# A change to a kernel

A Trainium2 kernel in raw Bass. Each change is traced through the code before it is run; then its result is given, and at the end why.

## The inputs

From the reference program:

~~~python
D_MODEL = 1024
BATCH = 1
SEQ = 256
DEPTH = 2
D_MIX = D_MODEL
HG_WIDTH = D_MIX // 2
HG_HEAD_DIM = 128
HG_HEADS = HG_WIDTH // HG_HEAD_DIM
HG_CHUNK = 64
NSA_WIDTH = D_MIX - HG_WIDTH
NSA_HEAD_DIM = 64
NSA_HEADS = NSA_WIDTH // NSA_HEAD_DIM
NSA_KV_GROUPS = 2
NSA_HPG = NSA_HEADS // NSA_KV_GROUPS
CMP_BLOCK = 32
CMP_STRIDE = 16
CMP_HIDDEN = 128
SLC_BLOCK = 64
SLC_TOPK = 16
SLC_LOCAL = 2
WINDOW = 512
Q_BLOCK = 64
N_BUCKETS = 32
MAX_DISTANCE = 128
D_FF = ((8 * D_MODEL // 3 + 255) // 256) * 256
ALPHA = (2.0 * DEPTH) ** 0.25
BETA = (8.0 * DEPTH) ** -0.25
KV_W = NSA_KV_GROUPS * NSA_HEAD_DIM
SPLIT_SIZES = (HG_WIDTH, HG_WIDTH, HG_WIDTH, HG_WIDTH, NSA_WIDTH, KV_W, KV_W, KV_W, KV_W, KV_W, KV_W, 3 * NSA_HEADS)
D_IN = sum(SPLIT_SIZES)
NEG = -1e30
BIG = 1e9
PLE_DIM = 256
Q_BLOCK_2 = 128
EPS = 1e-6
MLA_HEADS = 8
MLA_Q_RANK = 256
MLA_KV_RANK = 128
MLA_NOPE = 64
MLA_ROPE = 32
MLA_V = 64
ROPE_THETA = 10000.0
DIFF_HEADS = 4
DIFF_QK = 64
DIFF_V = 128
def setup_inputs(seed=0):
    out = dict(first_inputs(seed))
    for name, value in second_inputs(seed + 1).items():
        if name != "x":
            out[name + "_2"] = value
    return out
def setup_inputs(seed=0):
    import zlib
    import numpy as np
    out = dict(_drawn_inputs(seed))
    spreads = {}
    factors = {'hg_lb_param': 3.218,
     'hg_norm_w': 8.0,
     'cmp_pos_k': 8.0,
     'cmp_pos_v': 8.0,
     'rel_bias': 6.722,
     'g_q_lora_2': 8.0,
     'g_kv_lora_2': 7.511,
     'g_mla_q_2': 8.0,
     'g_mla_k_2': 8.0,
     'lam_q2_2': 6.424,
     'lam_k2_2': 3.379,
     'g_win_q_2': 7.715,
     'g_win_k_2': 8.0,
     'conv_b_2': 4.36,
     'g_ple_in_2': 5.563}
    for name, (base, spread) in spreads.items():
        noise = np.random.default_rng([zlib.crc32(name.encode()), seed]).standard_normal(out[name].shape)
        drawn = base * np.exp(spread * noise) if base else spread * noise
        out[name] = jnp.asarray(drawn.astype(out[name].dtype))
    for name, factor in factors.items():
        out[name] = (out[name] * factor).astype(out[name].dtype)
    return out
~~~

## The kernel

This version passes the check below. Parts that the changes do not touch are left out, as marked.

~~~python
from contextlib import ExitStack
import numpy as np
import concourse.bass as bass
from concourse import mybir
F32 = mybir.dt.float32
F32R = mybir.dt.float32r
ACT = mybir.ActivationFunctionType
ALU = mybir.AluOpType
AX = mybir.AxisListType
P = 128
S = 256
T = S // P
D = 1024
KT = D // P
# ... lines 15 to 21 left out
RING = 7
# ... lines 23 to 42 left out
def ffn_order():
    order = []
    for i in range(FT):
        order += [f"gate{i}", f"up{i}"]
# ... lines 47 to 50 left out
def ffn_order1():
    order = [f"first_gate{n}" for n in range(4)] + [f"first_up{n}" for n in range(4)]
    for i in range(FIRST, FT):
        order += [f"gate{i}", f"up{i}", f"down{i - TAIL}"]
# ... lines 55 to 57 left out
UNITS2 = ([f"c{k}" for k in range(4)] + [f"dq{k}" for k in range(4)] + [f"dk{k}" for k in range(4)]
          + [f"dv{k}" for k in range(4)] + ["uq0", "uq1", "ukv"] + [f"sq{k}" for k in range(4)]
          + [f"skv{k}" for k in range(4)] + [f"gl{i}" for i in range(24)] + [f"br{i}" for i in range(12)]
# ... lines 61 to 65 left out
def banks1(layer):
# ... lines 67 to 113 left out
    work("yt00", "yt01", "yt10", "yt11", "gu4", "ht0", "ht1", *[f"gu{i}" for i in range(FIRST + 1, FT)])
    out.extend([("first_gate0", 0), ("first_gate1", 2), ("first_up0", 1), ("first_up1", 3), ("down0", 0), ("down1", 2)])
    return out
def banks2():
# ... lines 118 to 131 left out
    for i in range(ITEMS + 2):
# ... lines 133 to 144 left out
        if i < 24:
            work(f"gl{i}")
# ... lines 147 to 149 left out
    work("yt00", "yt01", "yt10", "yt11", *[f"gu{i}" for i in range(FT)])
# ... lines 151 to 161 left out
    def __init__(self, sem, per_layer, before=0):
        self.sem, self.per, self.before = sem, per_layer, before
# ... lines 164 to 180 left out
    def bank(self, at, name):
        return self.use[at.index][name][0]
# ... lines 183 to 190 left out
    def fills(self, at, name):
        return self.full_sem[self.bank(at, name)], 1
# ... lines 193 to 208 left out
    mla_roped=(0, 1), od_squared=(0, 1), od_rstd=(0, 1), sink_in=(0, 1), sink_exp=(0, 1), o3_ready=(0, 1),
    gate_sig=(0, 8), merge_ready=(0, 8), merge_hi=(0, 8), merge_lo=(0, 8), conv_ready=(0, 22),
    ple_sig=(0, 4), ple_done=(0, 4),
)
LO = [("dve", 0, 5), ("dve", 1, 5), ("pool", 0, 2), ("dve", 2, 5), ("dve", 3, 5), ("pool", 1, 2), ("dve", 4, 5)]
MASK_AT = [128 + sum(P // s for s in LEVELS[:n]) for n in range(len(LEVELS) - 1)] + [0]
CONSTS = dict(ident=(0, 128), valid=(254, 32), own_head=(286, 8))
N_CONST = 294
PARAM1 = dict(lbp=(0, 8), layer=(8, 1), gnorm=(9, 1), pos=(10, 32), w2k=(42, 64), w2v=(106, 64))
N_PARAM1 = 170
PARAM2 = dict(g_lora=(0, 3), g_dq=(3, 1), g_dk=(4, 1), g_sq=(5, 1), g_sk=(6, 1), g_do=(7, 1), conv=(8, 66),
              conv_b=(74, 22), g_mla=(96, 192), sink=(288, 8), lam_q=(296, 128), lam_k=(424, 128), lam_init=(552, 2))
N_PARAM2 = 554
def program(nc, stream, x_in, consts_in, onehot_in, rb_in, flip_in, param1_in, rows1_in,
            pos_in, freq_in, band_in, param2_in, rows2_in, pe_in, out):
    ctx = ExitStack()
    base_units = [0, L * N1]
    n_units = [N1, N2]
    total_units = L * (N1 + N2)
    with ctx:
        top = [nc.sbuf_base + (-nc.sbuf_base) % 32]
        def sb(name, shape, dtype=F32, at=None):
            size = 4 * int(np.prod(shape[1:]))
            if at is None:
                at = top[0]
                top[0] += size + (-size) % 32
            assert at + size <= nc.sbuf_usable_end, (name, at + size)
            return nc.alloc_sbuf_tensor_at(name, shape, dtype, offset=at)
        def sem(name):
            return ctx.enter_context(nc.semaphore(name))
        bank = [ctx.enter_context(nc.psum_tensor(f"bank{b}", [P, 512], F32)) for b in range(8)]
        raw = sb("raw", [P, RING, UNIT])
# ... lines 241 to 248 stand in the diff
        eps5 = sb("eps5", [P, 1])
# ... lines 250 to 257 stand in the diff
        param2 = sb("param2", [P, N_PARAM2])
        arena = top[0]
        param1 = sb("param1", [P, N_PARAM1])
        rows_at = top[0]
        rows1 = sb("rows1", [P, 2, D])
        bias = sb("bias", [P, NH, 384])
        bias_c = sb("bias_c", [P, T, NH, 16])
        one = 4 * D
        hgrn = top[0]
        hq = sb("hq", [P, HD, S])
        log_f = sb("log_f", [P, HD, S])
        hk = sb("hk", [P, HD, S])
        hv = sb("hv", [P, T, 512])
        hg = sb("hg", [P, HD, S])
        t1 = sb("t1", [P, HD, S])
        t2 = sb("t2", [P, HD, S])
        am = sb("am", [P, 2, 512])
        nq_at = top[0]
# ... lines 276 to 307 left out
        top1 = top[0]
# ... lines 309 to 311 left out
        top[0] = arena
        e = sb("e", [P, T, D])
        top[0] += 4 * (N_PARAM1 + -N_PARAM1 % 8)
        gain = sb("gain", [P, D])
        y_at = top[0]
        y = sb("y", [P, T, D])
        top[0] = y_at
        o3 = sb("o3", [P, T, 3 * 512])
        gl_at = top[0]
        gl = sb("gl", [P, 24, S])
        z_at = top[0]
        z2 = sb("z2", [P, 4, 512])
        sq2 = sb("sq2", [P, T, 512])
        pt_at = top[0]
        p_t2 = sb("p_t2", [P, 2, 512])
        dv_at = top[0]
# ... lines 328 to 380 left out
        banks = Banks([sem(f"bank_full{b}") for b in range(8)], [sem(f"bank_free{b}") for b in range(8)],
                      [banks1(l) for l in range(L)] + [banks2() for l in range(L)])
        raw_full = [sem(f"raw_full{i}") for i in range(RING)]
# ... lines 384 to 386 left out
        before = dict(unit_begun=RING, x_ready=4, lo_dve=RING - 2, lo_pool=3)
# ... lines 388 to 390 left out
        unit_begun = Count(sem("unit_begun"), (N1, N2), RING)
        hi_done = Count(sem("hi_done"), (N1, N2))
        lo_dve = Count(sem("lo_dve"), (N1 // RING * 5, N2 // RING * 5), 5)
        lo_pool = Count(sem("lo_pool"), (N1 // RING * 2, N2 // RING * 2), 2)
# ... lines 395 to 440 left out
        def read_p2(eng, at, i):
# ... lines 442 to 444 left out
            target, source = p_t2[:, i % 2, :], bank[banks.bank(at, f"p{i}")][:]
            if i % 2:
                ins = eng.tensor_copy(target, source)
            else:
                ins = eng.activation(target, source, ACT.Copy)
            ins.then_inc(*banks.frees(at, f"p{i}"))
        def read_mt(eng, at, n):
            eng.wait_ge(*banks.full(at, f"mt{n}"))
            target = (mq_t if n < 4 else mk_t)[:, 2 * (n % 4):2 * (n % 4) + 2, :]
            source = bank[banks.bank(at, f"mt{n}")][0:96, :].rearrange("p (k s) -> p k s", s=S)
            if n % 2:
                ins = eng.tensor_copy(target, source)
            else:
                ins = eng.activation(target, source, ACT.Copy)
# ... lines 459 to 462 left out
        def lo_taken(at, u):
            engine, rank, per_round = LO[u % RING]
            count = lo_pool if engine == "pool" else lo_dve
            return count(at, u // RING * per_round + rank + 1)
# ... lines 467 to 480 left out
        def _(sp):
# ... lines 482 to 487 left out
            for i in range(RING):
                stream_unit(slice(i, i + 1), i)
# ... lines 490 to 506 left out
            with sp.Fori(1, (total_units + RING) // RING) as r:
                for i in range(RING):
                    engine, rank, per_round = LO[i]
                    sp.wait_ge((lo_pool if engine == "pool" else lo_dve).sem, r * per_round + (rank + 1))
                    stream_unit(bass.ds(r * RING + i, 1), i)
# ... lines 512 to 516 left out
        class Splitter:
            def __init__(self, eng, part):
                self.eng, self.part = eng, part
            def start(self, at):
                self.at, self.next = at, RING - 1 if at.index else 0
            def upto(self, end):
                for u in range(self.next, end):
                    i = u % RING
                    if self.part == "hi":
                        self.eng.wait_ge(*unit_landed(self.at, u))
                        self.eng.wait_ge(*unit_begun(self.at, u - RING + 2))
                        self.eng.activation(w_hi[:, i, :], raw[:, i, :], ACT.Copy).then_inc(hi_done.sem, 1)
                    elif LO[i][0] == self.part:
                        self.eng.wait_ge(*hi_done(self.at, u + 1))
                        self.eng.tensor_tensor(w_lo[:, i, :], raw[:, i, :], w_hi[:, i, :].bitcast(F32),
# ... lines 532 to 534 left out
            def ahead(self, u):
                self.upto(u + RING)
        def unit_landed(at, u):
            rounds = base_units[at.block] // RING + u // RING + 1
            return raw_full[u % RING], at.reg * (16 * (n_units[at.block] // RING)) + 16 * rounds
        @block.tensor
        def _(pe):
            def use_unit(at, u):
                pe.wait_ge(*lo_taken(at, u))
            def feature_major(at, u, target, hi, lo, kts, begin=True, w0=0, k0=0, rounded=None, split=None):
                if begin:
                    use_unit(at, u)
                i = u % RING
                for n in range(0, kts, 4):
                    if rounded:
                        rounded(n // 4)
                    for k, (a, b) in enumerate(((w_hi, hi), (w_lo, hi), (w_hi, lo))):
                        if k == 2 and split:
                            split(n // 4)
                        for kt in range(n, n + 4):
                            mm = pe.matmul(target, a[:, i, w0 + kt * P:w0 + (kt + 1) * P], b[:, k0 + kt, :],
                                           start=kt + k == 0, stop=k == 2 and kt == kts - 1)
# ... lines 557 to 562 stand in the diff
                i, ends, begun = u % RING, [], not begins
                for t in tiles:
                    for k, (a, b) in enumerate(((hi, w_hi), (hi, w_lo), (lo, w_hi))):
                        if k == 2 and split:
                            split()
                        for j in range(kts):
                            for (target, c0, cn) in targets[t]:
                                mm = pe.matmul(target, a[:, kt0 + j, t * P:(t + 1) * P],
                                               b[:, i, j * width + c0:j * width + c0 + cn],
                                               start=first and j + k == 0,
                                               stop=last and j == kts - 1 and k == 2)
                                if not begun:
                                    mm.then_inc(unit_begun.sem, 1)
                                    begun = True
                    ends.append(mm)
                return ends
            def token_split(at, units, t, targets, hi, lo, kt0, kts, width, first, last, rounded=None, split=None):
                for n, u in enumerate(units):
                    if rounded:
                        rounded(n)
                    ends = token_major(at, u, targets, hi, lo, kt0 + n * kts, kts, width,
# ... lines 584 to 599 left out
                        mm = pe.transpose(b[:, k * S + t * P:k * S + (t + 1) * P], source(k, t), ident)
                mm.then_inc(*banks.fills(at, name))
            def wide(b0):
                return [[(bank[b0 + 2 * t + h][:], h * 512, 512) for h in range(2)] for t in range(T)]
            def tile_parts(at, name, t, first):
                return (lambda h: pe.wait_ge(*x_hi(at, first + 2 * t + h + 1)),
                        lambda h: pe.wait_ge(*banks.read(at, f"{name}{t}{h}")))
            def feed_forward(at, uid, hidden_hi, hidden_lo, yt_first):
                def rounded(h):
                    for t in range(T):
                        tile_parts(at, "yt", t, yt_first)[0](h)
                def split(h):
                    for t in range(T):
                        tile_parts(at, "yt", t, yt_first)[1](h)
                for i in range(FT):
                    name = f"gu{i}"
                    pe.wait_ge(*banks.free(at, name))
# ... lines 617 to 623 stand in the diff
                        if k == 0:
                            pe.wait_ge(*banks.free(at, "down0"))
                            pe.wait_ge(*banks.free(at, "down1"))
                        pe.wait_ge(*c["h_hi"](at, k + 1))
                        token_major(at, uid[f"down{k}"], wide(0), hidden_hi, hidden_lo, k % TAIL, 1, D, k == 0, False,
                                    split=lambda: pe.wait_ge(*c["h_lo"](at, k + 1)))
                assert (FT - TAIL) % TAIL == 2
                last_down(at, uid, hidden_hi, hidden_lo)
            def last_down(at, uid, hidden_hi, hidden_lo):
                for t in range(T):
                    for n, k in enumerate(range(FT - TAIL, FT)):
                        pe.wait_ge(*c["h_hi"](at, k + 1))
                        ends = token_major(at, uid[f"down{k}"], wide(0), hidden_hi, hidden_lo, k % TAIL, 1, D, False,
                                           k == FT - 1, [t], (n == 0) == (t == 0),
                                           lambda: pe.wait_ge(*c["h_lo"](at, k + 1)))
                    ends[0].then_inc(*banks.fills(at, f"down{t}"))
            def first_block(at):
                uid = place(UNITS1)
                if at.index == 0:
                    pe.wait_ge(ident_in_sem, 16)
                for t in range(T):
                    tile_turned(at, "xt", t, x, lambda h: pe.wait_ge(*x_ready(at, 2 * t + h - 3)))
                    if at.index == 0 and t == 0:
                        pe.wait_ge(small_in, 32)
                        pe.wait_ge(*banks.free(at, "rev"))
                        pe.matmul(bank[banks.bank(at, "rev")][0:8, 0:384], rb[:], onehot[:], start=True, stop=True
                                  ).then_inc(*banks.fills(at, "rev"))
                    if t == 0:
                        pe.wait_ge(*banks.free(at, "hi"))
                    rounded, split = tile_parts(at, "xt", t, 0)
                    end = token_split(at, [uid[f"hi{k}"] for k in range(4)], t,
                                      [[(bank[tt][:], 0, 512)] for tt in range(T)], x_t_hi, x_t_lo, 0, 2, 512,
                                      True, True, lambda n: rounded(n // 2), lambda n: split(n // 2))
                end.then_inc(*banks.fills(at, "hi"))
# ... lines 658 to 664 stand in the diff
                    pe.wait_ge(flip_in_sem, 16)
                    pe.wait_ge(bias_loaded, 32)
                    flat = bias_r[:].rearrange("p h n -> p (h n)")
                    for n in range(6):
                        pe.wait_ge(*banks.free(at, f"flip{n}"))
                        pe.matmul(bank[banks.bank(at, f"flip{n}")][:], flip[:], flat[:, 512 * n:512 * n + 512],
                                  start=True, stop=True).then_inc(*banks.fills(at, f"flip{n}"))
                def hidden(kv, half):
                    name = f"hid{'kv'[kv]}"
                    if half == 0:
                        pe.wait_ge(*banks.free(at, name))
                        pe.wait_ge(*c["blocks_lo"](at, 1))
                    b = bank[banks.bank(at, name)]
                    u = uid[f"w1{'kv'[kv]}{half}"]
                    use_unit(at, u)
                    for j in range(8):
                        w = slice(j * P, (j + 1) * P)
                        for k, a in enumerate((w_hi, w_lo)):
                            mm = pe.matmul(b[:, 0:64], a[:, u % RING, w],
                                           blocks_hl[:, kv, half * 8 + j].rearrange("p two n -> p (two n)"),
                                           start=half + j + k == 0, stop=half == 1 and j == 7 and k == 1)
                            if j + k == 0:
                                mm.then_inc(unit_begun.sem, 1)
                    if half == 1:
                        mm.then_inc(*banks.fills(at, name))
                def values(k):
                    if k == 0:
                        pe.wait_ge(*banks.free(at, "vv"))
                    ends = token_major(at, uid[f"vv{k}"], [[(bank[2 + t][:, 0:280], 0, 280)] for t in range(T)],
                                       x_t_hi, x_t_lo, 3 * k, 3 if k < 2 else 2, 280, k == 0, k == 2)
# ... lines 695 to 751 left out
                def nsa_scores(k):
# ... lines 753 to 760 left out
                    for t, (c0, c1) in enumerate(((0, P), (P, 384))):
                        for g in range(2):
                            name, half = f"s{2 * k + g}", slice(64 * g, 64 * g + 64)
# ... lines 764 to 774 left out
                def nsa_weigh(i):
# ... lines 776 to 786 left out
                    o = slice(h * 64, h * 64 + 64)
# ... lines 788 to 910 left out
                token_major(at, uid["wo7"], wide(0), n_t_hi, n_t_lo, 3, 1, D, False, False)
                for t in range(T):
                    token_split(at, [uid[f"wo{k}"] for k in range(4)], t, wide(0), o_t_hi, o_t_lo, 0, 1, D, False, True,
                                lambda n: pe.wait_ge(*c["ho_hi"](at, n // 2 + 1)),
                                lambda n: pe.wait_ge(*c["ho_lo"](at, n // 2 + 1))).then_inc(*banks.fills(at, f"mix{t}"))
                for t in range(T):
                    tile_turned(at, "yt", t, x, lambda h: pe.wait_ge(*x_ready(at, 2 * t + h + 1)))
                    rounded, split = tile_parts(at, "yt", t, 6)
                    pe.wait_ge(*banks.free(at, f"first_gate{t}"))
                    token_split(at, [uid[f"first_gate{n}"] for n in range(4)], t,
                                [[(bank[2 * tt][:], 0, 512)] for tt in range(T)], x_t_hi, x_t_lo, 0, 2, 512, True, True,
                                lambda n: rounded(n // 2), lambda n: split(n // 2)
                                ).then_inc(*banks.fills(at, f"first_gate{t}"))
                for t in range(T):
                    pe.wait_ge(*banks.free(at, f"first_up{t}"))
                    token_split(at, [uid[f"first_up{n}"] for n in range(4)], t,
                                [[(bank[2 * tt + 1][:], 0, 512)] for tt in range(T)], x_t_hi, x_t_lo, 0, 2, 512, True, True
                                ).then_inc(*banks.fills(at, f"first_up{t}"))
# ... lines 929 to 941 stand in the diff
                        pe.wait_ge(*banks.free(at, "down1"))
                    pe.wait_ge(*c["h_hi"](at, k + 1))
                    token_major(at, uid[f"down{k}"], wide(0), hs_hi, hs_lo, k % TAIL, 1, D, k == 0, False,
                                split=lambda: pe.wait_ge(*c["h_lo"](at, k + 1)))
                last_down(at, uid, hs_hi, hs_lo)
            def second_block(at):
                uid = place(UNITS2)
                def feed(names, hi, lo, targets, kts, width, full_names, k_first=0, arrive=None):
                    for n, name in enumerate(names):
                        if arrive:
                            pe.wait_ge(*banks.read(at, f"{arrive}{n * kts // 2}"))
                        ends = token_major(at, uid[name], targets, hi, lo, k_first + n * kts, kts, width,
                                           n == 0, n == len(names) - 1)
                    if len(full_names) == 1:
                        ends[1].then_inc(*banks.fills(at, full_names[0]))
                    else:
                        ends[0].then_inc(*banks.fills(at, full_names[0]))
                        ends[1].then_inc(*banks.fills(at, full_names[1]))
# ... lines 960 to 972 left out
                for t in range(T):
# ... lines 974 to 977 left out
                    end = token_split(at, [uid[f"c{k}"] for k in range(4)], t, pair_of(0, 416), x_t_hi, x_t_lo, 0, 2, 416,
# ... lines 979 to 981 left out
                feed([f"dq{k}" for k in range(4)], x_t_hi, x_t_lo, pair_of(2, 512), 2, 512, ["dq"])
# ... lines 983 to 989 left out
                feed([f"dk{k}" for k in range(4)], x_t_hi, x_t_lo, pair_of(0, 512), 2, 512, ["dk"])
# ... lines 991 to 993 left out
                feed([f"dv{k}" for k in range(4)], x_t_hi, x_t_lo, pair_of(2, 512), 2, 512, ["dv"])
# ... lines 995 to 1008 left out
                feed([f"sq{k}" for k in range(4)], x_t_hi, x_t_lo, pair_of(0, 512), 2, 512, ["sq"])
                pe.wait_ge(*banks.free(at, "skv"))
                feed([f"skv{k}" for k in range(4)], x_t_hi, x_t_lo, pair_of(2, 256), 2, 256, ["skv"])
                def scores_pair(i):
# ... lines 1013 to 1022 left out
                    for t in range(T):
                        for half in range(2):
                            rows_of = slice(64 * half, 64 * half + 64)
# ... lines 1026 to 1050 left out
                def weigh2(i):
# ... lines 1052 to 1057 left out
                    for t in range(T):
                        for kk in range(T):
                            if i < WIN:
                                v, o = dv[:, kk, (i % 4) * P:(i % 4 + 1) * P], slice((i % 4) * P, (i % 4 + 1) * P)
                            elif i < MLA:
                                v, o = sv[:, kk, 64 * (h // 4):64 * (h // 4) + 64], slice(64 * h, 64 * h + 64)
                            else:
                                v, o = mv[:, kk, h, :], slice(64 * h, 64 * h + 64)
# ... lines 1066 to 1081 left out
                for i in range(ITEMS + 3):
                    if i < MLA and i % 2 == 0:
                        scores_pair(i)
                    elif MLA <= i < ITEMS:
                        scores2(i)
                    if 2 <= i < ITEMS + 2:
                        turn2(i - 2)
                    if i >= 3:
                        weigh2(i - 3)
                    if i in MLA_TURNS:
                        if i == 9:
                            pe.wait_ge(*c["mla_roped"](at, 1))
                        mla_turn(i - 9)
                        mla_turn(i - 8)
                    if i == 3:
                        heads_turned("sqt0", 3, sqn, 0, 2)
                        heads_turned("sqt1", 3, sqn, 2, 2)
                    elif i == 5:
# ... lines 1100 to 1106 stand in the diff
                    transposed(at, f"ot{j}", lambda k, t: o3[:, t, (2 * j + k) * P:(2 * j + k + 1) * P])
                for i in range(24):
                    b = i % 3
                    pe.wait_ge(*banks.free(at, f"br{i}"))
                    if i < 3:
                        pe.wait_ge(*x_hi(at, 8 + 2 * b))
                    def split(n):
                        pe.wait_ge(*banks.read(at, f"ot{2 * b}"))
                        pe.wait_ge(*banks.read(at, f"ot{2 * b + 1}"))
                    feature_major(at, uid[f"br{i // 2}"], bank[banks.bank(at, f"br{i}")][:, 0:S], o_t_hi, o_t_lo, 4,
                                  begin=i % 2 == 0, w0=i % 2 * 512, k0=4 * b, split=split if i < 3 else None).then_inc(*banks.fills(at, f"br{i}"))
                pe.wait_ge(*banks.free(at, "wo0"))
                pe.wait_ge(*banks.free(at, "wo1"))
                for k in range(4):
                    pe.wait_ge(*c["merge_hi"](at, k + 1))
                    token_major(at, uid[f"wo{k}"], wide(0), x_t_hi, x_t_lo, k, 1, D, k == 0, False,
                                split=lambda: pe.wait_ge(*c["merge_lo"](at, k + 1)))
                for t in range(T):
                    token_split(at, [uid[f"wo{k}"] for k in range(4, 8)], t, wide(0), x_t_hi, x_t_lo, 4, 1, D, False, True,
# ... lines 1126 to 1135 left out
                for t in range(T):
# ... lines 1137 to 1139 left out
                    token_split(at, [uid[f"pg{k}"] for k in range(4)], t, wide(0), x_t_hi, x_t_lo, 0, 1, D, True, False,
                                lambda n: rounded(0), lambda n: split(0))
                for t in range(T):
                    pe.wait_ge(*banks.read(at, f"zt{t}1"))
                    token_split(at, [uid[f"pg{k}"] for k in range(4, 8)], t, wide(0), x_t_hi, x_t_lo, 4, 1, D, False, True
# ... lines 1145 to 1150 left out
        def _(act):
# ... lines 1152 to 1170 left out
            def round_tile(at, name, t, first):
                for h in range(2):
                    act.wait_ge(*banks.full(at, f"{name}{t}{h}"))
                    act.activation(x_t_hi[:, 4 * h:4 * h + 4, t * P:(t + 1) * P],
                                   bank[banks.bank(at, f"{name}{t}{h}")][:].rearrange("p (k s) -> p k s", s=P), ACT.Copy
                                   ).then_inc(x_hi.sem, 1)
            def round_bank(at, name, target, n):
                act.wait_ge(*banks.full(at, name))
                act.activation(target, bank[banks.bank(at, name)][:, 0:n], ACT.Copy).then_inc(x_hi.sem, 1)
            def read_bank(at, name, target, source, func=ACT.Copy):
                act.wait_ge(*banks.full(at, name))
                act.activation(target, source(bank[banks.bank(at, name)]), func).then_inc(*banks.frees(at, name))
# ... lines 1183 to 1190 left out
            def first_block(at):
# ... lines 1192 to 1200 left out
                def projected(name, target):
                    split.ahead(uid[name])
                    read_bank(at, name, target, lambda b: b[:, 0:S])
# ... lines 1204 to 1348 left out
                for i in range(2):
                    act.wait_ge(*c["ho_done"](at, i + 1))
                    act.activation(o_t_hi[:, 2 * i:2 * i + 2, :], t1[:, 2 * i:2 * i + 2, :], ACT.Copy
# ... lines 1352 to 1375 left out
                for i in range(FIRST, FT):
# ... lines 1377 to 1385 left out
                    split.ahead(uid[f"up{i}"])
                    act.wait_ge(*banks.full(at, f"gu{i}"))
                    act.activation(gs[:, i % 2, :], bank[banks.bank(at, f"gu{i}")][:, 0:S], ACT.Silu
                                   ).then_inc(c["gate_silu"].sem, 1)
                    act.wait_ge(*banks.read(at, f"gu{i}"))
                    if i >= TAIL:
                        act.wait_ge(*unit_begun(at, uid[f"down{i - TAIL}"] + 2))
# ... lines 1393 to 1430 left out
            def round_gained(at, name, target, gain, kts=2):
                act.wait_ge(*banks.full(at, name))
                for k in range(kts):
                    ins = act.activation(target[:, k, :], bank[banks.bank(at, name)][:, k * S:(k + 1) * S], ACT.Copy,
# ... lines 1435 to 1449 left out
            def read_heads(at, name, target, gain):
                act.wait_ge(*banks.full(at, name))
                n = target.shape[1] * S if len(target.shape) == 3 else S
                act.activation(target, bank[banks.bank(at, name)][:, 0:n], ACT.Copy, scale=gain
                               ).then_inc(*banks.frees(at, name))
            def second_block(at):
# ... lines 1456 to 1501 left out
                act.activation(qk[:, 0, 8:16, 64:96], kr[:, 0, :].unsqueeze(1).broadcast_to([P, 8, 32]), ACT.Copy
# ... lines 1503 to 1512 left out
                for i in range(ITEMS + 2):
# ... lines 1514 to 1546 left out
                    if i < 24:
                        split.ahead(uid[f"gl{i}"])
                        read_bank(at, f"gl{i}", gl[:, i, :], lambda b: b[:, 0:S])
                load_embedding(at)
                act.wait_ge(*banks.read(at, "gl23"))
                for m in range(2):
                    act.activation(gl[:, 3 * m:3 * m + 3, :], gl[:, 3 * m:3 * m + 3, :], ACT.Sigmoid
                                   ).then_inc(c["gate_sig"].sem, 1)
                for j in range(6):
                    if j in (2, 3):
                        round_gained(at, f"ot{j}", o_t_hi[:, 2 * j:2 * j + 2, :], lambda k: par2("g_do"))
                    else:
                        round_bank(at, f"ot{j}", o_t_hi[:, 2 * j:2 * j + 2, :], 512)
                for m in range(8):
                    if m >= 2:
                        act.activation(gl[:, 3 * m:3 * m + 3, :], gl[:, 3 * m:3 * m + 3, :], ACT.Sigmoid
# ... lines 1563 to 1565 left out
                    act.activation(x_t_hi[:, m, :], merged[:, m % 2, :], ACT.Copy).then_inc(c["merge_hi"].sem, 1)
# ... lines 1567 to 1587 left out
                for i in range(FT):
                    if i == FT // 2:
                        load_gain(at, 3)
                    split.ahead(uid[f"up{i}"])
                    act.wait_ge(*c["conv_ready"](at, i + 1))
                    act.activation(gs2[:, i % 2, :], cv[:, i % 2, :], ACT.Gelu_apprx_tanh).then_inc(c["gate_silu"].sem, 1)
                    act.wait_ge(*banks.read(at, f"gu{i}"))
                    if i >= TAIL:
                        act.wait_ge(*unit_begun(at, uid[f"down{i - TAIL}"] + 2))
# ... lines 1597 to 1637 left out
        def _(dve):
# ... lines 1639 to 1662 left out
            def rest_of_bank(at, name, hi_count, hi, target):
                dve.wait_ge(*x_hi(at, hi_count))
                dve.tensor_tensor(target, bank[banks.bank(at, name)][:].rearrange("p (k s) -> p k s", s=S),
                                  hi.bitcast(F32), ALU.subtract).then_inc(*banks.frees(at, name))
            def rest_of_tile(at, name, t, first):
                for h in range(2):
                    dve.wait_ge(*x_hi(at, first + 2 * t + h + 1))
                    tokens = slice(t * P, (t + 1) * P)
                    dve.tensor_tensor(x_t_lo[:, 4 * h:4 * h + 4, tokens],
                                      bank[banks.bank(at, f"{name}{t}{h}")][:].rearrange("p (k s) -> p k s", s=P),
                                      x_t_hi[:, 4 * h:4 * h + 4, tokens].bitcast(F32), ALU.subtract
                                      ).then_inc(*banks.frees(at, f"{name}{t}{h}"))
            def layer_norm(at, which, sums, t, between=None, later=None):
# ... lines 1676 to 1690 left out
                for h in range(2):
                    cols = slice(h * 512, h * 512 + 512)
# ... lines 1693 to 1699 left out
                for h in range(2):
                    cols = slice(h * 512, h * 512 + 512)
                    dve.scalar_tensor_tensor(x[:, t, cols], y1[:, t, cols], stat[:, 8 + t:9 + t], rows1[:, 1, cols],
                                             ALU.mult, ALU.add).then_inc(x_ready.sem, 1)
            def first_block(at):
# ... lines 1705 to 1725 left out
                for kv in range(2):
                    ins = dve.tensor_copy(blocks[:, kv, :, 15:16], par1("pos")[:, 16 * kv:16 * kv + 16].unsqueeze(2))
# ... lines 1728 to 1739 left out
                step(dve.tensor_tensor(e.rearrange("p (a h) -> p a h", a=2), e.rearrange("p (a h) -> p a h", a=2),
                                       r.unsqueeze(1).broadcast_to([P, 2, 4]), ALU.mult))
# ... lines 1742 to 1762 left out
                def decays(n):
# ... lines 1764 to 1767 left out
                    if n == 0:
                        v = e.rearrange("p (h t s) -> p h t s", h=HD, t=T)
                        b = log_f[:].rearrange("p h (t s) -> p h t s", t=T)
                        dve.tensor_tensor(v[:, :, 0, :], b[:, :, 0, P - 1:P].broadcast_to([P, HD, P]), b[:, :, 0, :],
                                          ALU.subtract)
                        dve.tensor_copy(v[:, :, 1, :], b[:, :, 1, :]).then_inc(c["decay_in"].sem, 1)
                    else:
# ... lines 1775 to 1777 left out
                        ref = b[:, :, 0, s - 1:s].broadcast_to([P, D // (2 * s), s])
# ... lines 1779 to 1797 left out
                def masked(name, s=None):
# ... lines 1799 to 1805 left out
                    else:
                        n, at0 = P // s, MASK_AT[LEVELS.index(s)]
                        ins = dve.tensor_tensor(a.rearrange("p (m n s) -> p m n s", n=n, s=s),
                                                b.rearrange("p (m n s) -> p m n s", n=n, s=s),
                                                consts[:, at0:at0 + n].unsqueeze(1).unsqueeze(3).broadcast_to([P, 4, n, s]),
# ... lines 1811 to 1873 left out
                step(dve.tensor_tensor(hx.rearrange("p (k n) -> p k n", k=2), hin,
                                       hin[:, :, 15:16].broadcast_to([P, 2, 32]), ALU.add))
# ... lines 1876 to 1884 left out
                dve.tensor_tensor(hid_v[:], hx[:, 32:64].rearrange("p (g n) -> p g n", g=2).unsqueeze(2)
                                  .broadcast_to([P, 2, NH, 16]),
                                  hw[:, 32:64].rearrange("p (g n) -> p g n", g=2).unsqueeze(2)
                                  .broadcast_to([P, 2, NH, 16]), ALU.mult).then_inc(c["hid_ready"].sem, 1)
# ... lines 1889 to 1897 left out
                dve.tensor_tensor(vc_own[:].rearrange("p (g j) d -> p g j d", g=2),
                                  b[:, 64:192].rearrange("p (g d) -> p g d", g=2).unsqueeze(2).broadcast_to([P, 2, 4, 64]),
                                  const("own_head").rearrange("p (g j) -> p g j", g=2).unsqueeze(3).broadcast_to([P, 2, 4, 64]),
# ... lines 1901 to 1912 left out
                for t in range(T):
                    ins = dve.tensor_tensor(no[:, t, :].rearrange("p (h d) -> p h d", h=NH),
                                            bank[2 + t][:].rearrange("p (h d) -> p h d", h=NH),
                                            sums4[:, 0, :, t].unsqueeze(2).broadcast_to([P, NH, 64]), ALU.mult)
# ... lines 1917 to 1948 left out
                dve.tensor_tensor(zc3, zc3, mc.unsqueeze(2).broadcast_to([P, 16, 16]), ALU.subtract
# ... lines 1950 to 1958 left out
                step(dve.tensor_tensor(zc4, zc4, const("valid").rearrange("p (t n) -> p t n", t=T).unsqueeze(2)
                                       .broadcast_to([P, T, NH, 16]), ALU.mult))
                dve.tensor_tensor(zc3, zc3, sc.unsqueeze(2).broadcast_to([P, 16, 16]), ALU.mult
# ... lines 1962 to 1975 left out
                for t in range(T):
                    ins = dve.tensor_tensor(no2[:].rearrange("p (h d) -> p h d", h=NH),
                                            bank[t][:].rearrange("p (h d) -> p h d", h=NH),
                                            sums4[:, 1, :, t].unsqueeze(2).broadcast_to([P, NH, 64]), ALU.mult)
# ... lines 1980 to 2018 left out
                for i in range(2):
                    dve.wait_ge(*c["ho_hi"](at, i + 1))
                    dve.tensor_tensor(o_t_lo[:, 2 * i:2 * i + 2, :], t1[:, 2 * i:2 * i + 2, :],
                                      o_t_hi[:, 2 * i:2 * i + 2, :].bitcast(F32), ALU.subtract).then_inc(c["ho_lo"].sem, 1)
# ... lines 2023 to 2042 left out
                for i in range(FIRST, FT):
# ... lines 2044 to 2048 left out
                    split.ahead(uid[f"up{i}"])
# ... lines 2050 to 2052 left out
                    dve.tensor_tensor(hs[:, i % 2, :], gs[:, i % 2, :], bank[banks.bank(at, f"gu{i}")][:, S:2 * S], ALU.mult
                                      ).then_inc(*banks.frees(at, f"gu{i}"))
# ... lines 2055 to 2073 left out
            def rms_apply(at, which, t):
                dve.wait_ge(*gain_loaded(at, (16, 32, 64)[which]))
                dve.wait_ge(*c["x_rstd"](at, 2 * which + t + 1))
                for h in range(2):
                    cols = slice(h * 512, h * 512 + 512)
                    dve.scalar_tensor_tensor(y[:, t, cols], x[:, t, cols], stat[:, 8 + t:9 + t], gain[:, cols],
                                             ALU.mult, ALU.mult).then_inc(c["y_ready"].sem, 1)
            def rest_gained(at, name, hi_count, hi, target, gain, kts=2):
                dve.wait_ge(*x_hi(at, hi_count))
                for k in range(kts):
                    ins = dve.scalar_tensor_tensor(target[:, k, :], bank[banks.bank(at, name)][:, k * S:(k + 1) * S],
# ... lines 2085 to 2094 left out
            def head_scale(at, name, n, heads, b0, target):
                dve.wait_ge(*c["head_rstd"](at, n))
                r = head_ms[:, 0:T * heads].rearrange("p (t h) -> p t h", t=T)
                for t in range(T):
                    ins = dve.tensor_tensor(target[:, t, 0:64 * heads].rearrange("p (h d) -> p h d", d=64),
                                            bank[b0 + t][:, 0:64 * heads].rearrange("p (h d) -> p h d", d=64),
                                            r[:, t, :].unsqueeze(2).broadcast_to([P, heads, 64]), ALU.mult)
# ... lines 2102 to 2104 left out
            def read_heads(at, name, target, gain):
                dve.wait_ge(*banks.full(at, name))
                dve.tensor_scalar(target, bank[banks.bank(at, name)][:].rearrange("p (k s) -> p k s", s=S), gain, None,
                                  ALU.mult).then_inc(*banks.frees(at, name))
            def weighted(target, b0, r, heads):
                for t in range(T):
                    ins = dve.tensor_tensor(target(t).rearrange("p (h d) -> p h d", h=heads),
                                            bank[b0 + t][:].rearrange("p (h d) -> p h d", h=heads),
                                            r[:, :, t].unsqueeze(2).broadcast_to([P, heads, 512 // heads]), ALU.mult)
                return ins
            def second_block(at):
# ... lines 2116 to 2163 left out
                dve.tensor_copy(qk[:, 1, 8:16, 64:96], kr[:, 1, :].unsqueeze(1).broadcast_to([P, 8, 32])
# ... lines 2165 to 2192 left out
                def rope(t):
                    dve.wait_ge(*c["mla_scaled"](at, t + 1))
                    x1, x2 = qk[:, t, :, 64:80], qk[:, t, :, 80:96]
                    cos = rope_cs[:, t, 0, :].unsqueeze(1).broadcast_to([P, 16, ROPE])
                    sin = rope_cs[:, t, 1, :].unsqueeze(1).broadcast_to([P, 16, ROPE])
# ... lines 2198 to 2205 left out
                for i in range(ITEMS + 2):
# ... lines 2207 to 2245 left out
                    if i == 17:
                        dve.wait_ge(*c["od_rstd"](at, 1))
                        od = o3[:, :, 512:1024].rearrange("p t (h d) -> p t h d", d=P)
                        step(dve.tensor_tensor(od, od, od_ms.rearrange("p (t h) -> p t h", t=T).unsqueeze(3)
                                               .broadcast_to([P, T, 4, P]), ALU.mult))
                    if i in MLA_TURNS:
                        read_mt(dve, at, i - 8)
                    if i == 17:
                        dve.tensor_tensor(sink_part.rearrange("p (h t) -> p h t", t=T),
                                          neg_max[:, 16:32].rearrange("p (h t) -> p h t", t=T),
                                          par2("sink").unsqueeze(2).broadcast_to([P, 8, T]), ALU.add
# ... lines 2257 to 2265 left out
                    if i < 24:
                        split.ahead(uid[f"gl{i}"] - 2)
# ... lines 2268 to 2274 left out
                for j in range(6):
                    hi, lo = o_t_hi[:, 2 * j:2 * j + 2, :], o_t_lo[:, 2 * j:2 * j + 2, :]
# ... lines 2277 to 2280 left out
                def rest_of_merged(m):
                    dve.wait_ge(*c["merge_hi"](at, m + 1))
                    dve.tensor_tensor(x_t_lo[:, m, :], merged[:, m % 2, :], x_t_hi[:, m, :].bitcast(F32), ALU.subtract
                                      ).then_inc(c["merge_lo"].sem, 1)
                for m in range(8):
# ... lines 2286 to 2290 left out
                    for b in range(3):
                        i = 3 * m + b
                        target = v if b == 0 else merged_b[:, b - 1, :]
                        dve.wait_ge(*banks.full(at, f"br{i}"))
                        dve.tensor_tensor(target, bank[banks.bank(at, f"br{i}")][:, 0:S], gl[:, i, :], ALU.mult
# ... lines 2296 to 2325 left out
                for i in range(FT):
                    split.ahead(uid[f"up{i}"])
# ... lines 2328 to 2336 left out
                    dve.wait_ge(*banks.full(at, f"gu{i}"))
                    if i >= 2:
                        dve.wait_ge(*c["gate_silu"](at, i - 1))
                    g, v, w = bank[banks.bank(at, f"gu{i}")][:, 0:S], cv[:, i % 2, :], par2("conv")[:, 3 * i:3 * i + 3]
# ... lines 2341 to 2347 left out
                    dve.tensor_tensor(hs2[:, i % 2, :], gs2[:, i % 2, :], bank[banks.bank(at, f"gu{i}")][:, S:2 * S],
                                      ALU.mult).then_inc(*banks.frees(at, f"gu{i}"))
# ... lines 2350 to 2394 left out
        def _(pool):
# ... lines 2396 to 2433 left out
            def second_block(at):
# ... lines 2435 to 2447 left out
                for t in range(T):
                    split.ahead(uid[f"gl{2 + 2 * t}"])
                    pool.wait_ge(*c["mla_rstd"](at, t + 1))
                    step(pool.tensor_tensor(qk[:, t], qk[:, t], mla_ms[:, 16 * t:16 * t + 16].unsqueeze(2)
                                            .broadcast_to([P, 16, 96]), ALU.mult))
                    split.ahead(uid[f"gl{3 + 2 * t}"])
                    v = qk[:, t].rearrange("p (a n) d -> p a n d", a=2)
                    pool.tensor_tensor(v, v, par2("g_mla").rearrange("p (a d) -> p a d", a=2).unsqueeze(2)
                                       .broadcast_to([P, 2, 8, 96]), ALU.mult).then_inc(c["mla_scaled"].sem, 1)
# ... lines 2457 to 2461 left out
            pool.nop().then_inc(unit_begun.sem, RING)
# ... lines 2463 to 2478 left out
def rows(w, kts):
# ... lines 2480 to 2482 left out
    for i in range(0, k // P, kts):
        part = tiles[i:i + kts]
# ... lines 2485 to 2487 left out
def ffn_units(gate, up, down, order):
    tiles = dict(gate=columns(gate), up=columns(up), down=rows(down, 1),
                 first_gate=rows(gate[:, :FIRST * P], 2), first_up=rows(up[:, :FIRST * P], 2))
# ... lines 2491 to 2508 left out
def stream_second(a, l):
    w = a["w_in_2"][l]
    pair = [h * 64 + d for j in range(4) for h in (j, 4 + j) for d in range(64)]
    latents, dq, dk, dv, sq, skv, gl = np.split(w, [416, 928, 1440, 1952, 2464, 2720], axis=1)
    by_tile = columns(gl).reshape(3, 8, P, UNIT).transpose(1, 0, 2, 3).reshape(24, P, UNIT)
# ... lines 2514 to 2521 left out
def params_second(a):
    def tiles(name, n):
        return a[name].reshape(L, n, P).transpose(0, 2, 1)
    def twice(name):
        return np.concatenate([a[name]] * 2, axis=1)[:, :, None]
    def everywhere(v):
        return np.broadcast_to(v[:, None, :], (L, P, v.shape[1]))
    conv = a["conv_w_2"].reshape(L, 3, FT, P).transpose(0, 3, 2, 1).reshape(L, P, 3 * FT)
    lam_init = np.array([0.8 - 0.6 * np.exp(-0.3 * l) for l in range(L)])
    parts = [tiles("g_q_lora_2", 2),
             tiles("g_kv_lora_2", 1), twice("g_diff_q_2"), twice("g_diff_k_2"), twice("g_win_q_2"), twice("g_win_k_2"),
# ... lines 2533 to 2558 left out
def kernel(**inputs):
# ... lines 2560 to 2563 left out
    stream = np.concatenate([stream_first(a, l) for l in range(L)] + [stream_second(a, l) for l in range(L)]
                            + [np.zeros((RING, P, UNIT), np.float32)])
# ... lines 2566 to 2572 left out
    pos = np.concatenate([np.broadcast_to(positions, (P, S)), positions.reshape(T, P).T], axis=1)
# ... lines 2574 to 2578 left out
    arrays = dict(stream=stream, x_in=a["x"][0], consts=consts, onehot=onehot, rb=rb,
                  flip=np.eye(P, dtype=np.float32)[::-1], param1=param1, rows1=rows1, positions=pos,
                  freq=np.broadcast_to(theta, (P, ROPE)), band=band, param2=params_second(a), rows2=rows2,
# ... lines 2582 to 2592 left out
~~~

## The check

Each version is built for the chip and then run in the instruction-level simulator with its race detector on. The run must end, and the outputs must be finite and agree with the reference within bounds. A version can fail by a data race, a semaphore race, a deadlock, NaN or inf, wrong values, a read of memory that it has not written, or a refusal by the build. The simulator fills memory that was never written with NaN and refuses most reads of bytes that still belong to an earlier tile.

## Change 1, to the kernel above

~~~diff
--- before.py
+++ after.py
@@ -241,8 +241,8 @@
         w_hi = sb("w_hi", [P, RING, UNIT], F32R)
         w_lo = sb("w_lo", [P, RING, UNIT], F32R)
         x = sb("x", [P, T, D])
-        x_t_hi = sb("x_t_hi", [P, KT, S], F32R)
-        x_t_lo = sb("x_t_lo", [P, KT, S], F32R)
+        x_t = sb("x_t", [P, KT, 2, S], F32R)
+        x_t_hi, x_t_lo = x_t[:, :, 0, :], x_t[:, :, 1, :]
         consts = sb("consts", [P, N_CONST])
         ones = sb("ones", [P, P])
         mean_ones = sb("mean_ones", [P, P])
@@ -250,8 +250,8 @@
         eps6 = sb("eps6", [P, 1])
         stat = sb("stat", [P, 64])
         o_base = top[0]
-        o_t_hi = sb("o_t_hi", [P, 12, S], F32R)
-        o_t_lo = sb("o_t_lo", [P, 12, S], F32R)
+        o_t = sb("o_t", [P, 12, 2, S], F32R)
+        o_t_hi, o_t_lo = o_t[:, :, 0, :], o_t[:, :, 1, :]
         dist = sb("dist", [P, T, S])
         dist_w = sb("dist_w", [P, T, S])
         rope_cs = sb("rope_cs", [P, T, 2, ROPE])
@@ -557,6 +557,18 @@
                             if begin and kt + k == 0:
                                 mm.then_inc(unit_begun.sem, 1)
                 return mm
+            def feature_folded(at, u, target, both, kts, begin=True, w0=0, k0=0):
+                if begin:
+                    use_unit(at, u)
+                i = u % RING
+                twice = target.unsqueeze(1).broadcast_to([P, 2, S])
+                for kt in range(kts):
+                    w = slice(w0 + kt * P, w0 + (kt + 1) * P)
+                    mm = pe.matmul(target, w_lo[:, i, w], both[:, k0 + kt, 0, :], start=kt == 0, stop=False)
+                    if begin and kt == 0:
+                        mm.then_inc(unit_begun.sem, 1)
+                    mm = pe.matmul(twice, w_hi[:, i, w], both[:, k0 + kt], start=False, stop=kt == kts - 1)
+                return mm
             def token_major(at, u, targets, hi, lo, kt0, kts, width, first, last, tiles=range(T), begins=True,
                             split=None):
                 use_unit(at, u)
@@ -617,7 +629,7 @@
                     b = bank[banks.bank(at, name)]
                     feature_major(at, uid[f"gate{i}"], b[:, 0:S], x_t_hi, x_t_lo, KT,
                                   rounded=rounded if i == 0 else None, split=split if i == 0 else None)
-                    feature_major(at, uid[f"up{i}"], b[:, S:2 * S], x_t_hi, x_t_lo, KT
+                    feature_folded(at, uid[f"up{i}"], b[:, S:2 * S], x_t, KT
                                   ).then_inc(*banks.fills(at, name))
                     if 1 <= i <= FT - TAIL:
                         k = i - 1
@@ -658,7 +670,7 @@
                 def projections(names):
                     for name in names:
                         pe.wait_ge(*banks.free(at, name))
-                        feature_major(at, uid[name], bank[banks.bank(at, name)][:, 0:S], x_t_hi, x_t_lo, KT
+                        feature_folded(at, uid[name], bank[banks.bank(at, name)][:, 0:S], x_t, KT
                                       ).then_inc(*banks.fills(at, name))
                 projections(["kc", "vc", "ks", "nq0"])
                 def bias_turned():
@@ -929,13 +941,13 @@
                 for i in range(FIRST, FT):
                     pe.wait_ge(*banks.free(at, f"gu{i}"))
                     b = bank[banks.bank(at, f"gu{i}")]
-                    feature_major(at, uid[f"gate{i}"], b[:, 0:S], x_t_hi, x_t_lo, KT)
+                    feature_folded(at, uid[f"gate{i}"], b[:, 0:S], x_t, KT)
                     if i == FIRST:
                         for t in range(T):
                             pe.wait_ge(*banks.read(at, f"first_up{t}"))
                         for j in range(2):
                             transposed(at, f"ht{j}", lambda k, t: h_first[:, t, (2 * j + k) * P:(2 * j + k + 1) * P])
-                    feature_major(at, uid[f"up{i}"], b[:, S:2 * S], x_t_hi, x_t_lo, KT).then_inc(*banks.fills(at, f"gu{i}"))
+                    feature_folded(at, uid[f"up{i}"], b[:, S:2 * S], x_t, KT).then_inc(*banks.fills(at, f"gu{i}"))
                     k = i - TAIL
                     if k == 0:
                         pe.wait_ge(*banks.free(at, "down0"))
@@ -1100,7 +1112,7 @@
                         heads_turned("skt", 4, skn, 0, 1)
                     if i < 24:
                         pe.wait_ge(*banks.free(at, f"gl{i}"))
-                        feature_major(at, uid[f"gl{i}"], bank[banks.bank(at, f"gl{i}")][:, 0:S], x_t_hi, x_t_lo, KT
+                        feature_folded(at, uid[f"gl{i}"], bank[banks.bank(at, f"gl{i}")][:, 0:S], x_t, KT
                                       ).then_inc(*banks.fills(at, f"gl{i}"))
                 pe.wait_ge(*c["o3_ready"](at, 1))
                 for j in range(6):
~~~

### Trace

1. Hunks in order.
   - `x_t_hi`, `x_t_lo` become views of one tensor `x_t` [P, 8, 2, 256].
   - `o_t_hi`, `o_t_lo` become views of `o_t` [P, 12, 2, 256], just after `o_base`.
   - New helper `feature_folded`: one matmul with `w_lo`, one with `w_hi` per kt, the second into `twice`.
   - `feed_forward`: `up{i}` folded, into `b[:, S:2 * S]` of the `gu{i}` bank.
   - `projections`: every name passed to it folded, kc, vc, ks, nq0 among them.
   - First block, `FIRST..FT`: both gate and up folded.
   - Second block: `gl{i}` folded.

2. Space. `x_t_hi` and `x_t_lo` took 8·256·4 = 8192 bytes each; `x_t` takes 16384. The o pair took 12288 each; `o_t` takes 24576. All sizes are multiples of 32, so `top[0]` after each pair is unchanged. Nothing later moves, and there is no growth.

3. Does interleaving change which bytes each user touches? `x_t_hi[:, k, :]` lies at k·2048 bytes from the base of `x_t`, and `x_t_lo[:, k, :]` at k·2048 + 1024. Each (k, half) has its own 1024 bytes, so the two views never overlap. `round_tile` writes `x_t_hi[:, 4 * h:4 * h + 4, t * P:(t + 1) * P]`, a three-dim pattern of steps 512 and 1, which stays within dim 0 for partitions. `rest_of_tile` uses the matching low view. Both are legal element-aligned SBUF patterns.

4. Is `o_base` used for overlays? In the first block the printed code uses kts 0 to 3 of the o pair: formerly bytes 0..4095 and 12288..16383 from `o_base`, now 0..8191. An overlay placed at bytes 4096..8191 would now be hit. The lines that use `o_base`, and the placement of `n_t_hi` and `n_t_lo`, are left out, so this cannot be settled from the print. It remains a risk.

5. Operand form of `round_bank(at, f"ot{j}", o_t_hi[:, 2 * j:2 * j + 2, :], 512)`. The source is a [P, 512] bank slice, and the target is [P, 2, 256], formerly contiguous, now with a gap of 256 elements between rows. The element count is still 512 on both sides, and the logical shapes differed before the change as well. Whether the builder or simulator needs them mergeable is not shown. In element order the mapping is right: bank column k·256+s goes to row k, column s.

6. Waits of the folded calls. In `feed_forward` with i = 0, the gate call keeps `rounded` and `split`, which wait on `x_hi` and `banks.read` for all four yt parts. `up0` follows on the same PE queue, so both halves of `x_t` are ready. In `projections`, the `hi{k}` token_splits for both t have already waited through `rounded` and `split`. For gate FIRST, `first_gate{t}` has likewise waited over both t. For `gl{i}`, the earlier `c{k}` token_split reads the same tensors; its wait arguments are partly left out, but the following `dq` feed already consumes both x views. These reads are ordered as they were.

7. Unit bookkeeping. `use_unit` waits `lo_taken(at, u)`. The low splitter waits `hi_done` for u+1, so both halves of the weight slot are ready before the first matmul, which now reads `w_lo`. The increment `mm.then_inc(unit_begun.sem, 1)` fires once, at kt = 0, as before. MATMULs complete in program order, so unit u begun still shows unit u−1 finished. No count changes, and no deadlock or semaphore fault follows.

8. Accumulation bits for kt = 0 in kc, whose target is columns 0..255. The `w_lo` matmul has `start=True`: it clears the bits of the bank on the written quadrants, then overwrites 256 columns and sets their bits. The following `w_hi` matmul has `start=False` and finds every one of those bits set, so each output element should be added. For `up{i}` the start clears the gate half's bits as well, but the gate group ended before it, and its data are not cleared. That closes the two-group question.

9. The destination of the second matmul:
   `twice = target.unsqueeze(1).broadcast_to([P, 2, S])`.
   Its free pattern is [0, 2], [1, 256], 512 output elements on 256 distinct PSUM words. The moving operand `both[:, k0 + kt]` is [2, 256], 512 contiguous elements, within the 512-column limit and one bank. Counts agree: column n carries w_hi·hi[n], and column 256+n carries w_hi·lo[n]. Both name word n.

10. Does the one instruction add both products into word n? The intended result is old + w_hi·hi[n] + w_hi·lo[n]. That needs the second visit to read the word that the first visit has just stored. The has_written rule is stated per element of an output (the Trainium skill, PSUM); the skill does not say what happens when one matmul names an element twice. If the values are formed from the destination read once for all 512 positions and then stored, the last write wins: word n = old + w_hi·lo[n], and the term w_hi·hi[n] is lost.

11. Size of that loss, followed for kt = 0, 3 and 7. At kt = 0, old = w_lo·hi. After the fold the word would hold w_lo·hi + w_hi·lo, with the main product missing. At kt = 3 and kt = 7 the same happens, and the group ends as only the two small correction sums. Every output of `projections` (kc, vc, ks, nq0 among them), gl, up and first-block gate from FIRST on would be almost zero. The values stay finite, since every word is written, but the errors would be of order one relative to the true projection.

12. Could the build refuse the destination? The start is element aligned, the partition step is one row, and the pattern lies inside the target. The Trainium skill warns that a DMA destination naming an element more than once loses additions (DMA page), but states no such ban for TensorE. A refusal is possible, not shown. A race between separate instructions does not arise here, because PE MATMULs keep order.

13. Weighing. The semaphore counts, waits, space and moving-operand shape hold. Two doubts are left open: the overlay at `o_base` and the split target of `round_bank`. The riskiest new access is the zero-step accumulating output `twice`, and no printed line closes it. If repeated positions are really accumulated in stream order, the three-term product is exact and the version would pass. If they are evaluated as one vector read and store, the first and largest product vanishes from the first projection onward. The forecast leans to finite but wrong values, with a sizeable chance that streaming accumulation makes it pass and a smaller chance of a builder refusal.

Verdict before the run: it gives wrong values (chance of passing: 42 in 100).

### Result

The version was refused by the build.

~~~text
AssertionError: Matmult output 0 (bank5): the access pattern [[512, 128], [0, 2], [1, 256]] ([step, count] pairs, steps in elements) names some elements more than once. No semaphore wait can go between two writes of one instruction, and bass does not define which of them stays (an accumulating DMA loses additions). Name each element once, or split the instruction into several, each waiting for the one before to complete.
  line 1159, in _: first_block(Layer(0, l))
  line 675, in first_block: projections(["kc", "vc", "ks", "nq0"])
  line 673, in projections: feature_folded(at, uid[name], bank[banks.bank(at, name)][:, 0:S], x_t, KT
  line 570, in feature_folded: mm = pe.matmul(twice, w_hi[:, i, w], both[:, k0 + kt], start=False, stop=kt == kts - 1)
~~~

## Why change 1 failed

Another version passed the same check. Against the failing version (the hunks that bear on the fault; 3 others are left out):

~~~diff
--- before.py
+++ after.py
@@ -557,18 +559,6 @@
                             if begin and kt + k == 0:
                                 mm.then_inc(unit_begun.sem, 1)
                 return mm
-            def feature_folded(at, u, target, both, kts, begin=True, w0=0, k0=0):
-                if begin:
-                    use_unit(at, u)
-                i = u % RING
-                twice = target.unsqueeze(1).broadcast_to([P, 2, S])
-                for kt in range(kts):
-                    w = slice(w0 + kt * P, w0 + (kt + 1) * P)
-                    mm = pe.matmul(target, w_lo[:, i, w], both[:, k0 + kt, 0, :], start=kt == 0, stop=False)
-                    if begin and kt == 0:
-                        mm.then_inc(unit_begun.sem, 1)
-                    mm = pe.matmul(twice, w_hi[:, i, w], both[:, k0 + kt], start=False, stop=kt == kts - 1)
-                return mm
             def token_major(at, u, targets, hi, lo, kt0, kts, width, first, last, tiles=range(T), begins=True,
                             split=None):
                 use_unit(at, u)
@@ -629,7 +619,7 @@
                     b = bank[banks.bank(at, name)]
                     feature_major(at, uid[f"gate{i}"], b[:, 0:S], x_t_hi, x_t_lo, KT,
                                   rounded=rounded if i == 0 else None, split=split if i == 0 else None)
-                    feature_folded(at, uid[f"up{i}"], b[:, S:2 * S], x_t, KT
+                    feature_major(at, uid[f"up{i}"], b[:, S:2 * S], x_t_hi, x_t_lo, KT
                                   ).then_inc(*banks.fills(at, name))
                     if 1 <= i <= FT - TAIL:
                         k = i - 1
@@ -670,7 +660,7 @@
                 def projections(names):
                     for name in names:
                         pe.wait_ge(*banks.free(at, name))
-                        feature_folded(at, uid[name], bank[banks.bank(at, name)][:, 0:S], x_t, KT
+                        feature_major(at, uid[name], bank[banks.bank(at, name)][:, 0:S], x_t_hi, x_t_lo, KT
                                       ).then_inc(*banks.fills(at, name))
                 projections(["kc", "vc", "ks", "nq0"])
                 def bias_turned():
@@ -941,13 +931,13 @@
                 for i in range(FIRST, FT):
                     pe.wait_ge(*banks.free(at, f"gu{i}"))
                     b = bank[banks.bank(at, f"gu{i}")]
-                    feature_folded(at, uid[f"gate{i}"], b[:, 0:S], x_t, KT)
+                    feature_major(at, uid[f"gate{i}"], b[:, 0:S], x_t_hi, x_t_lo, KT)
                     if i == FIRST:
                         for t in range(T):
                             pe.wait_ge(*banks.read(at, f"first_up{t}"))
                         for j in range(2):
                             transposed(at, f"ht{j}", lambda k, t: h_first[:, t, (2 * j + k) * P:(2 * j + k + 1) * P])
-                    feature_folded(at, uid[f"up{i}"], b[:, S:2 * S], x_t, KT).then_inc(*banks.fills(at, f"gu{i}"))
+                    feature_major(at, uid[f"up{i}"], b[:, S:2 * S], x_t_hi, x_t_lo, KT).then_inc(*banks.fills(at, f"gu{i}"))
                     k = i - TAIL
                     if k == 0:
                         pe.wait_ge(*banks.free(at, "down0"))
@@ -1112,7 +1102,7 @@
                         heads_turned("skt", 4, skn, 0, 1)
                     if i < 24:
                         pe.wait_ge(*banks.free(at, f"gl{i}"))
-                        feature_folded(at, uid[f"gl{i}"], bank[banks.bank(at, f"gl{i}")][:, 0:S], x_t, KT
+                        feature_major(at, uid[f"gl{i}"], bank[banks.bank(at, f"gl{i}")][:, 0:S], x_t_hi, x_t_lo, KT
                                       ).then_inc(*banks.fills(at, f"gl{i}"))
                 pe.wait_ge(*c["o3_ready"](at, 1))
                 for j in range(6):
~~~

The rule comes from the message: an output access pattern may name each element only once. `feature_folded` builds `twice = target.unsqueeze(1).broadcast_to([P, 2, S])`. In `projections`, `target` is columns 0 to 255 of a bank, so the output pattern is [[512, 128], [0, 2], [1, 256]]. That is 2 × 256 = 512 output positions over 256 distinct elements per partition.

The first matmul of kt = 0 writes plain `target` and draws no complaint. The next, `mm = pe.matmul(twice, w_hi[:, i, w], both[:, k0 + kt], start=False, stop=kt == kts - 1)`, trips the assertion. The call chain runs from `first_block` through `projections(["kc", "vc", "ks", "nq0"])`. The first name in that list is `kc`, so the output in bank5 is likely its bank.

The fold meant w_hi·hi[n] and w_hi·lo[n] to add into word n inside one instruction. The builder says it does not define which of two such writes stays.

The repair deletes `feature_folded` and calls `feature_major` again at all five call sites. There `w_hi` with `hi` and `w_hi` with `lo` are separate matmuls, each naming 256 distinct elements. This cures the fault, since no zero-step output remains and all three product terms are still computed.

On a chip. The build refuses this version, so no program exists and nothing reaches a chip.

The trace in hindsight. Steps 9 and 10 found the right place: 512 positions on 256 distinct words, and the skill silent on one matmul naming a word twice. The error lies in step 12, "A refusal is possible, not shown", and in step 13, which ranks refusal below wrong values and below a pass. Both assumed without a check that the builder would lower a zero-step output. Steps 10 and 11 then worked out values for a program that never came to exist.

The printed `twice` line and the `pe.matmul(twice, ...)` line give the whole pattern, and any refusal by the build comes before any value. The Trainium skill's DMA page states the same hazard for DMA destinations only, so step 12 was right that it sets no ban for TensorE; the rule itself is the builder's.

The doubts of steps 4 and 5, the overlay at `o_base` and the gapped target of `round_bank`, were not run, since the build stopped first. The printed hunks of the passing version do not show how it lays out the x and o pairs, so they do not settle these doubts either.

To carry over. When a change passes a matmul an output made with `broadcast_to`, compare the number of output positions with the number of distinct elements. If an element is named twice, forecast a refusal by the build before reasoning about what would accumulate.
